# A change to a kernel

A Trainium2 kernel in Tile. Each change is traced through the code before it is run; then its result is given, and at the end why.

## The inputs

From the reference program:

~~~python
D_MODEL = 1024
BATCH = 1
SEQ = 2048
DEPTH = 2
DEC_BATCH = 8
DEC_SEQ = 8
PAST_LEN = 16384
PAGE_SIZE = 128
N_MIXERS = 2
N_LAYERS_A = (DEPTH + N_MIXERS - 1) // N_MIXERS
N_LAYERS_B = DEPTH // N_MIXERS
A_HEADS = 8
A_DK = 128
A_DV = 128
A_QK = A_HEADS * A_DK
A_VW = A_HEADS * A_DV
A_CONV_CH = 2 * A_QK + A_VW
CONV_W = 4
A_PROJ = A_CONV_CH + A_VW + 2 * A_HEADS
B_HEADS = 4
B_DK = 256
B_DV = 512
B_QK = B_HEADS * B_DK
B_VW = B_HEADS * B_DV
B_PROJ = 2 * B_QK + 2 * B_VW
CHUNK = 64
ROPE_BASE = 10000.0
EPS = 1e-6
F32 = jnp.float32
kernel_name = 'hybrid_gdn_retention_step'
_drawn_inputs = setup_inputs
def setup_inputs(seed: int = 0) -> dict:
    key = jax.random.key(seed)
    ks = jax.random.split(key, 16)
    nrm = jax.random.normal
    dt = jnp.exp(jax.random.uniform(ks[8], (N_LAYERS_A, A_HEADS), F32,
                                    math.log(1e-3), math.log(1e-1)))
    return {
        'x_prompt': nrm(ks[0], (BATCH, SEQ, D_MODEL), F32),
        'x_sample': nrm(ks[1], (DEC_BATCH, DEC_SEQ, D_MODEL), F32),
        'state_gdn_ssm': 0.1 * nrm(ks[2], (N_LAYERS_A, DEC_BATCH, A_HEADS, A_DK, A_DV), F32),
        'state_gdn_conv': nrm(ks[3], (N_LAYERS_A, DEC_BATCH, CONV_W - 1, A_CONV_CH), F32),
        'state_ret': 0.1 * nrm(ks[4], (N_LAYERS_B, DEC_BATCH, B_HEADS, B_DK, B_DV), F32),
        'norm_w': 1.0 + 0.02 * nrm(ks[5], (DEPTH, D_MODEL), F32),
        'w_in_a': nrm(ks[6], (N_LAYERS_A, D_MODEL, A_PROJ), F32) * D_MODEL ** -0.5,
        'conv_w_a': nrm(ks[7], (N_LAYERS_A, CONV_W, A_CONV_CH), F32) * CONV_W ** -0.5,
        'a_log_a': jnp.log(jax.random.uniform(ks[9], (N_LAYERS_A, A_HEADS), F32, 1.0, 16.0)),
        'dt_bias_a': dt + jnp.log(-jnp.expm1(-dt)),
        'onorm_a': 1.0 + 0.02 * nrm(ks[10], (N_LAYERS_A, A_DV), F32),
        'w_out_a': nrm(ks[11], (N_LAYERS_A, A_VW, D_MODEL), F32) * A_VW ** -0.5,
        'w_in_b': nrm(ks[12], (N_LAYERS_B, D_MODEL, B_PROJ), F32) * D_MODEL ** -0.5,
        'onorm_b': 1.0 + 0.02 * nrm(ks[13], (N_LAYERS_B, B_HEADS, B_DV), F32),
        'w_out_b': nrm(ks[14], (N_LAYERS_B, B_VW, D_MODEL), F32) * B_VW ** -0.5,
        'final_norm_w': 1.0 + 0.02 * nrm(ks[15], (D_MODEL,), F32),
    }
def setup_inputs(seed=0):
    import zlib
    import numpy as np
    out = dict(_drawn_inputs(seed))
    spreads = {}
    factors = {'onorm_a': 3.314, 'onorm_b': 6.04, 'final_norm_w': 2.848}
    for name, (base, spread) in spreads.items():
        noise = np.random.default_rng([zlib.crc32(name.encode()), seed]).standard_normal(out[name].shape)
        drawn = base * np.exp(spread * noise) if base else spread * noise
        out[name] = __import__('jax').numpy.asarray(drawn.astype(out[name].dtype))
    for name, factor in factors.items():
        out[name] = (out[name] * factor).astype(out[name].dtype)
    return out
~~~

## The kernel

This version passes the check below. Parts that the changes do not touch are left out, as marked.

~~~python
import math
from contextlib import ExitStack
import numpy as np
import concourse.bass as bass
import concourse.tile as tile
from concourse import mybir
from concourse._compat import with_exitstack
F32 = mybir.dt.float32
F32R = mybir.dt.float32r
AF = mybir.ActivationFunctionType
ALU = mybir.AluOpType
SEQ = 2048
D = 1024
NS = 64
AH = 8
BH = 4
EPS = 1e-6
TB = 512
PAST = 16384.0
_OUTS = lambda S: [
    ("yT", (D, S + NS)),
    ("ssm_p", (AH, 128, 128)),
# ... lines 23 to 28 left out
class _Pipe:
    def __init__(self):
        self.t = 0.0
        self.tasks = []
    def add(self, gen, prio, deps=(), lat=0.0):
        k = _Task(gen, prio, [d for d in deps if d is not None and not d.done], self.t + lat)
        self.tasks.append(k)
        return k
    def _runnable(self):
        return [k for k in self.tasks if all(d.done for d in k.deps)]
    def _step(self, k):
        try:
            k.ready = self.t + next(k.gen)
        except StopIteration:
            k.done = True
            self.tasks.remove(k)
    def pump(self):
        while True:
            c = [k for k in self._runnable() if k.ready <= self.t]
            if not c:
                return
            self._step(min(c, key=lambda k: (k.prio, k.ready)))
    def wait(self, *ks):
        for k in ks:
            while k is not None and not k.done:
                self.pump()
                if not k.done:
                    self.t = max(self.t, min(x.ready for x in self._runnable()))
    def drain(self):
        while self.tasks:
            self.wait(self.tasks[0])
class _Task:
    def __init__(self, gen, prio, deps, ready):
        self.gen, self.prio, self.deps, self.ready, self.done = gen, prio, deps, ready, False
@with_exitstack
def tile_hybrid(ctx: ExitStack, tc: tile.TileContext, a: dict, S: int):
    nc = tc.nc
    V, ACT, PL = nc.vector, nc.scalar, nc.gpsimd
    NB = S // TB
    SBO = 2
    XC = TB + NS
    pipe = _Pipe()
    def mm(out, lhsT, rhs, start=True, stop=True):
        ins = nc.tensor.matmul(out, lhsT, rhs, start=start, stop=stop)
        n = rhs.free_size()
        pipe.t += (max(0.4167 * n, 107.0) if rhs.dtype == F32R else max(1.667 * n, 110.0)) / 1000.0
        if PIN:
            tc.keep_in_program_order(ins)
    def tr(out, x):
        p = x.shape[0]
        ins = nc.tensor.transpose(out, x, ident[:p, :p])
        pipe.t += 0.11
        if PIN:
            tc.keep_in_program_order(ins)
    cst = ctx.enter_context(tc.tile_pool(name="cst", bufs=1))
    sb = ctx.enter_context(tc.tile_pool(name="sb", bufs=1))
    dr = ctx.enter_context(tc.tile_pool(name="dr", bufs=1, space=bass.MemoryType.DRAM))
    ab = ctx.enter_context(tc.tile_pool(name="ab", bufs=1))
    ps = ctx.enter_context(tc.tile_pool(name="ps", bufs=1, space=bass.MemoryType.PSUM))
    def pp(name):
        return ps.tile([128, 512], F32, tag="pp", bufs=3, name=name)
    def pf(name):
        return ps.tile([128, 512], F32, tag="f", bufs=2, name=name)
    def pc(name):
        return ps.tile([128, 512], F32, tag="c", bufs=2, name=name)
    def po(name):
        return ps.tile([128, 512], F32, tag="o", bufs=1, name=name)
    def until(task):
        while task is not None and not task.done:
            yield 0.3
    v3 = lambda t, b: t.rearrange("p (a b) -> p a b", b=b)
    blk = lambda t: t.rearrange("p (g s) -> p g s", s=32)[:, :, 0:8]
    oct_ = lambda t: t.rearrange("p (g s) -> p g s", s=8)
    x1p_d = dr.tile([D, S + NS], F32, name="x1p_d")
    x1_d = dr.tile([D, S + NS], F32, name="x1_d")
    def const(name, shape, src, pool=cst):
        t = pool.tile(list(shape), F32, name=name)
        nc.sync.dma_start(t, src)
        return t
    ident = const("ident", (128, 128), a["masks"][:, 0, :])
    ones = const("ones", (128, 128), a["masks"][:, 1, :])
    nw = const("nw", (128, 2, 8), a["norm_w"])
    fnw = const("fnw", (128, 8), a["fnw"])
    mhalf = cst.tile([128, 8], F32, name="mhalf")
    phalf = cst.tile([128, 8], F32, name="phalf")
    PL.memset(mhalf, -0.5)
    PL.memset(phalf, 0.5)
    ssB = cst.tile([128, NB, 4], F32, name="ssB")
    ssBs = cst.tile([64, 1], F32, name="ssBs")
    def wload(src):
        raw = sb.tile([128, 1024], F32, tag="wraw", bufs=2, name="wraw")
        nc.sync.dma_start(raw, src)
        w = sb.tile([128, 2, 1024], F32R, tag="w", bufs=2, name="w")
        ACT.copy(w[:, 0, :], raw)
        V.tensor_tensor(w[:, 1, :], raw, w[:, 0, :].bitcast(F32), op=ALU.subtract)
        return w
    def split(hi, lo, x):
        ACT.copy(hi, x)
        V.tensor_tensor(lo, x, hi.bitcast(F32), op=ALU.subtract)
    PASSES = ((0, 0), (0, 1), (1, 0))
    def proj(wk, xk, nk, width, name="pp"):
        ss = [(0, width)] if width <= 512 else [(0, width // 2), (width // 2, width)]
        pst = [pp(name) for _ in ss]
        for k in range(nk):
            for i, (wl, xl) in enumerate(PASSES):
                for (s, e), p in zip(ss, pst):
                    mm(p[:, : e - s], wk(k, wl), xk(k, xl)[:, s:e],
                       start=(k == 0 and i == 0), stop=(k == nk - 1 and i == 2))
            if k < nk - 1:
                pipe.pump()
        return [(p, s, e) for (s, e), p in zip(ss, pst)]
    def colproj2(srcs, xk, width):
        ws = [wload(c) for c in srcs]
        h = width // 2
        if width <= 512:
            pst = [[(pp("pp2"), 0, width)] for _ in srcs]
        else:
            pst = [[(pp("pp2"), 0, h), (pp("pp2"), h, width)], [(pp("pp2"), 0, h), (pc("pp2"), h, width)]]
        for k in range(8):
            for w, out in zip(ws, pst):
                for i, (wl, xl) in enumerate(PASSES):
                    for p, s, e in out:
                        mm(p[:, : e - s], w[:, wl, k * 128 : (k + 1) * 128], xk(k, xl)[:, s:e],
                           start=(k == 0 and i == 0), stop=(k == 7 and i == 2))
            if k < 7:
                pipe.pump()
        return pst
    def colproj(src, xk, width):
        w = wload(src)
        return proj(lambda k, wl: w[:, wl, k * 128 : (k + 1) * 128], xk, 8, width)
    def pieces(pst, lo, hi):
        out = []
        for p, s, e in pst:
            l, h = max(s, lo), min(e, hi)
            if l < h:
                out.append((p[:, l - s : h - s], l - lo, h - lo))
        return out
    def rstd_of(ms, out, rows, n):
        V.tensor_scalar(ms, ms, 1.0 / D, EPS, op0=ALU.mult, op1=ALU.add)
        PL.tensor_tensor(out, ms, mhalf[:rows, :n], op=ALU.pow)
    def bcast_rstd(r, rs, name):
        rb = sb.tile([128, XC], F32, tag="rb", name=name)
        p = pp("rbp")
        for c in range(4):
            dg = sb.tile([128, 128], F32, tag="dg", bufs=2, name="dg")
            V.tensor_scalar(dg, ident, r[:, c : c + 1], None, op0=ALU.mult)
            mm(p[:, c * 128 : (c + 1) * 128], ones, dg)
        ACT.copy(rb[:, :TB], p)
        if rs is not None:
            p = pp("rbs")
            dg = sb.tile([128, 128], F32, tag="dg", bufs=2, name="dgs")
            V.tensor_scalar(dg[:64, :64], ident[:64, :64], rs, None, op0=ALU.mult)
            mm(p[:, :NS], ones[:64, :], dg[:64, :64])
            ACT.copy(rb[:, TB:], p[:, :NS])
        return rb
    def build_xn(src, n, layer, rb, width):
        xn = []
        for k in range(8):
            xs = sb.tile([128, XC], F32, tag="xst", bufs=3, name="xs")
            nc.sync.dma_start(xs[:, :TB], src[k * 128 : (k + 1) * 128, n * TB : (n + 1) * TB])
            if width > TB:
                nc.sync.dma_start(xs[:, TB:], src[k * 128 : (k + 1) * 128, S : S + NS])
            t = sb.tile([128, XC], F32, tag="tmp", bufs=2, name="xt")
            V.scalar_tensor_tensor(t[:, :width], xs[:, :width], nw[:, layer, k : k + 1], rb[:, :width],
                                   op0=ALU.mult, op1=ALU.mult)
            x = sb.tile([128, 2, XC], F32R, tag=f"xn{k}", name=f"xn{k}")
            split(x[:, 0, :width], x[:, 1, :width], t[:, :width])
            xn.append(x)
        return xn
    sa = ExitStack()
    pa = sa.enter_context(tc.tile_pool(name="pa", bufs=1))
    dA = ctx.enter_context(tc.tile_pool(name="dA", bufs=2, space=bass.MemoryType.DRAM))
# ... lines 201 to 205 left out
    slot = const("slot", (128, 5), a["slot"], pa)
# ... lines 207 to 213 left out
    tail = pa.tile([128, 24, 3], F32, name="tail")
    PL.memset(tail, 0.0)
    CS = pa.tile([128, 24, NS], F32, name="CS")
    ZS = pa.tile([128, AH, NS], F32, name="ZS")
    OGS = pa.tile([128, AH, NS], F32, name="OGS")
    Sst = []
    for g in range(4):
        s = pa.tile([128, 2, 128], F32, name=f"Sst{g}")
        PL.memset(s, 0.0)
        Sst.append(s)
    stA = [None, None]
    def stats_A(n, samp, cs):
        if cs[0] == 0:
            stA[0] = sb.tile([128, 8], F32, tag="ss", bufs=2, name="ss")
            stA[1] = sb.tile([128, 8], F32, tag="rr", bufs=2, name="rr")
        ss, rr = stA
        for c in cs:
            xt = sb.tile([128, 1024], F32, tag="wraw", bufs=2, name="xnat")
            r0 = n * TB + c * 128
            nc.sync.dma_start(xt, a["x_nat"][r0 : r0 + 128, :])
            ACT.activation(xt, xt, AF.Square, accum_out=ss[:, c : c + 1])
        if cs[-1] == 3:
            rstd_of(ss[:, 0:4], rr[:, 0:4], 128, 4)
            if samp:
                xt = sb.tile([128, 1024], F32, tag="wraw", bufs=2, name="xnat")
                nc.sync.dma_start(xt[:64], a["x_nat"][S : S + NS, :])
                ACT.activation(xt[:64], xt[:64], AF.Square, accum_out=ss[:64, 4:5])
                rstd_of(ss[:64, 4:5], rr[:64, 4:5], 64, 1)
    def gates(ba, nq, samp, out):
        N8 = nq * 8
        def sm(name, keep=False):
            tag = ("s_" if samp and keep else "g_") + name
            return pa.tile([128, 4, 8], F32, tag=tag, bufs=1 if samp or not keep else 2, name=name)[:, :nq, :]
        fl = lambda t: t.rearrange("p q h -> p (q h)")
        bc = lambda t: t.unsqueeze(1).to_broadcast([128, nq, 8])
        yield 3.0
        gp = v3(pf("gp"), 128)
        for q in range(nq):
            tr(gp[:, q, :40], ba[:40, q * 128 : (q + 1) * 128])
        gt = pa.tile([128, 4, 40], F32, tag="gt", name="gt")[:, :nq, :]
        V.tensor_copy(gt, gp[:, :nq, :40])
        bb, aa = gt[:, :, 0:8], gt[:, :, 32:40]
        beta, xa, ax, e, u = sm("beta", True), sm("xa"), sm("ax"), sm("e"), sm("u")
        lu, nd, g = sm("lu"), sm("nd"), sm("g")
        V.tensor_tensor(xa, aa, bc(dtb), op=ALU.add)
# ... lines 259 to 266 left out
        V.scalar_tensor_tensor(lu, xa, 0.0, lu, op0=ALU.max, op1=ALU.add)
# ... lines 268 to 276 left out
        mm(gs[:, 1, :N8], onesS if samp else ones, fl(g))
        G, ks, eGl = sm("G", True), sm("ks", True), None
        V.tensor_copy(fl(G), gs[:, 0, :N8])
        V.tensor_tensor(fl(ks), gs[:, 1, :N8], fl(G), op=ALU.subtract)
        ACT.activation(ks, ks, AF.Exp)
        if not samp:
            eGl = sm("eGl", True)
            ACT.activation(fl(eGl), gs[:, 1, :N8], AF.Exp)
        yield 1.5
        gtp = pf("gtp")
        tr(gtp[:N8, :128], fl(G))
        gr = pa.tile([32, 128], F32, tag="gr", name="gr")
        V.tensor_copy(gr[:N8], gtp[:N8, :128])
        Gd = dA.tile([4, 8, 128], F32, tag="Gds" if samp else "Gd", name="Gd")
# ... lines 291 to 294 left out
    def norms(sq):
        npz = pf("npz")
        for u in range(8):
            mm(npz[:, u : u + 1], sq[:, u, :], ones[:, 0:1])
        n2 = pa.tile([128, 8], F32, tag="n2", bufs=2, name="n2")
        V.tensor_scalar(n2, npz[:, 0:8], EPS, None, op0=ALU.add)
        return n2
    def front_k(x, gt, nq, hsl, samp):
        nh = hsl.stop - hsl.start
        QK = x.QK
        u8 = lambda t: v3(t, nh)
        Gb = ab.tile([128, 8, 128], F32, tag="gd", bufs=2, name="Gb")
        for q in range(nq):
            nc.sync.dma_start(Gb[:, q * nh : (q + 1) * nh, :], gt["Gd"][q, hsl].partition_broadcast(128))
        dec = ab.tile([128, 8, 128], F32, tag="gd", bufs=2, name="dec")
# ... lines 310 to 312 left out
        rc = pa.tile([128, 8], F32, tag="rc", bufs=2, name="rc")
        V.reciprocal(rc, n2)
        Bv = pa.tile([128, 8], F32, tag="Bv", bufs=2, name="Bv")
        V.tensor_tensor(u8(Bv), gt["beta"][:, :, hsl], u8(rc), op=ALU.mult)
        nk = pa.tile([128, 8], F32, tag="nk", bufs=2, name="nk")
        PL.tensor_tensor(nk, n2, phalf, op=ALU.pow)
        kds = pa.tile([128, 8], F32, tag="kds", bufs=2, name="kds")
        V.tensor_tensor(u8(kds), gt["ks"][:, :, hsl], u8(Bv), op=ALU.mult)
        X = ab.tile([128, 8, 128], F32, tag="X", bufs=2, name="X")
# ... lines 322 to 336 left out
        if samp:
            x.el = pa.tile([128, 8, 4], F32, tag="el", name="el")
            V.tensor_copy(x.el.unsqueeze(3), Gb.rearrange("p u (g s) -> p u g s", s=32)[:, :, :, 7:8])
        x.X, x.dec, x.Gb, x.nk, x.kds = X, dec, Gb, nk, kds
    def front_x(x, samp):
        X = x.X
        sl = dA.tile([4, 8, 32, 32], F32, tag="sl", name="sl")
# ... lines 344 to 346 left out
        LP = ab.tile([128, 32, 32], F32, tag="LP", name="LP")
        VP = pa.tile([128, 32, 8], F32, tag="VP", name="VP")
# ... lines 349 to 352 left out
        for m in range(nst):
            n = nst - m
            ncol = m // 4 + 1
            tm = pa.tile([128, 256], F32, tag="tm", name="tm")
# ... lines 357 to 361 left out
        XP = pa.tile([128, 8, 32], F32, tag="XP", name="XP")
        ACT.copy(XP, VP.rearrange("p r c -> p c r"))
        sx = dA.tile([32, 8, 4, 32], F32, tag="sx", name="sx")
# ... lines 365 to 370 left out
        if samp:
            yield LAT_SUBS
            return
        VD = pa.tile([128, 8, 64], F32, tag="VD", name="VD")
        PL.memset(VD[0:32, :, 32:64], 0.0)
# ... lines 376 to 378 left out
        Pb = pa.tile([128, 8, 64], F32, tag="Pb", name="Pb")
# ... lines 380 to 407 left out
    def front_q(x):
        QK, dec, Gb, kds = x.QK, x.dec, x.Gb, x.kds
        Am = pa.tile([128, 8, 128], F32, tag="Am", name="Am")
        Kd = pa.tile([128, 8, 128], F32, tag="Kd", name="Kd")
# ... lines 412 to 414 left out
        eq = pa.tile([128, 8], F32, tag="eq", bufs=2, name="eq")
# ... lines 416 to 430 left out
    def front_v(x, VTq):
        vn = pa.tile([128, 8, 128], F32, tag="vn", name="vn")
        for q in range(2):
# ... lines 434 to 438 left out
            for u in range(4):
                tr(tp[:, u, :], VTu(u))
            V.tensor_tensor(vn[:, q4], tp, x.nk[:, q4].unsqueeze(2).to_broadcast([128, 4, 128]), op=ALU.mult)
            yield 1.0
        x.vn = vn
    posts = [None, None]
    def post(gen):
        posts.append(pipe.add(gen, 1, [posts[-1]]))
    def gdn_on(o, u0, x):
        ss = pa.tile([128, 2], F32, tag="oss", bufs=2, name="oss")
        on = pa.tile([128, 2, 128], F32, tag="on", bufs=2, name="on")
        for j in range(2):
            ACT.activation(on[:, j, :], o[:, j, :], AF.Square, scale=128.0 ** -0.5, accum_out=ss[:, j : j + 1])
        so = pa.tile([128, 2], F32, tag="so", bufs=2, name="so")
        PL.tensor_tensor(so, ss, x.eq[:, u0 : u0 + 2], op=ALU.add)
        PL.tensor_tensor(so, so, mhalf[:, :2], op=ALU.pow)
        V.tensor_tensor(on, o, so.unsqueeze(2).to_broadcast([128, 2, 128]), op=ALU.mult)
        return on
    def gdn_post(on, fin):
        yield LAT_O
        oT = v3(pc("oT"), 128)
        for j in range(2):
            tr(oT[:, j, :], on[:, j, :])
        fin(oT)
    def chain(n, g, x, Z, gt, OG):
        eGl = gt["eGl"]
        hsl = slice(2 * g, 2 * g + 2)
        S_ = Sst[g]
        QK, X, Am, Kd, vn = x.QK, x.X, x.Am, x.Kd, x.vn
        for c in range(4):
            u0 = 2 * c
            ks = v3(pc("ks")[:, :256], 128)
            for hh in range(2):
                mm(ks[:, hh, :], QK[:, u0 + hh, 0, :], S_[:, hh, :])
            cy = pa.tile([128, 2, 128], F32, tag="cy", name="cy")
            V.tensor_tensor(cy, vn[:, u0 : u0 + 2, :], ks, op=ALU.subtract)
            yield LAT_C
            yp = v3(pc("yp")[:, :256], 128)
            for hh in range(2):
                mm(yp[:, hh, :], X[:, u0 + hh, :], cy[:, hh, :])
            o = v3(po("o")[:, :256], 128)
            for hh in range(2):
                mm(o[:, hh, :], QK[:, u0 + hh, 1, :], S_[:, hh, :], start=(hh == 0), stop=False)
            V.tensor_tensor(S_, S_, eGl[:, c, hsl].unsqueeze(2).to_broadcast([128, 2, 128]), op=ALU.mult)
            y = pa.tile([128, 2, 128], F32, tag="y", name="y")
            ACT.copy(y, yp)
            yield LAT_C
            ds = v3(pc("ds")[:, :256], 128)
            for hh in range(2):
                mm(ds[:, hh, :], Kd[:, u0 + hh, :], y[:, hh, :])
            V.tensor_tensor(S_, S_, ds, op=ALU.add)
            for hh in range(2):
                mm(o[:, hh, :], Am[:, u0 + hh, :], y[:, hh, :], start=False, stop=(hh == 1))
            yield from until(posts[-2])
            on = gdn_on(o, u0, x)
            def fin(oT, c=c):
                og = pa.tile([128, 2, 128], F32, tag="og", bufs=2, name="og")
                tk = slice(c * 128, (c + 1) * 128)
                V.scalar_tensor_tensor(og, oT[:, 0:2], onA[:, 0:1], Z[:, :, tk], op0=ALU.mult, op1=ALU.mult)
                r = 2 * (g % 2)
                for j in range(2):
                    split(OG[r + j][:, 0, tk], OG[r + j][:, 1, tk], og[:, j, :])
# ... lines 501 to 504 left out
    def sample_qkv(s, x):
        QK = ab.tile([128, 8, 2, 128], F32, tag="QK", bufs=3, name="QKs")
        PL.memset(QK, 0.0)
        for u in range(8):
            half, h = u // 4, 4 * s + u % 4
            tok = slice(32 * half, 32 * half + 32)
            PL.tensor_copy(blk(QK[:, u, 1, :]), oct_(CS[:, h, tok]))
            PL.tensor_copy(blk(QK[:, u, 0, :]), oct_(CS[:, 8 + h, tok]))
        x.QK = QK
    def sample_v(s, q):
        VT = pa.tile([128, TB], F32, tag="acc", bufs=2, name="VTs")
        VT = v3(VT, 128)
        PL.memset(VT, 0.0)
        for u in range(4):
            PL.tensor_copy(blk(VT[:, u, :]), oct_(CS[:, 16 + 4 * s + u, 32 * q : 32 * q + 32]))
        return lambda u: VT[:, u, :]
    def chain_s(s, x):
        QK, X, Am, Kd, vn = x.QK, x.X, x.Am, x.Kd, x.vn
        for up in range(4):
# ... lines 524 to 528 left out
            for j in range(2):
                st = sb.tile([128, XC], F32, tag="xst", bufs=3, name="S4")
                st = v3(st[:, :TB], 128)
                nc.sync.dma_start(st, a["state_ssm"][bs, 4 * s + (u0 + j) % 4].rearrange("g k v -> k g v"))
                S4.append(st)
            yield 3.0
            ks = v3(pc("ks")[:, :256], 128)
            o = v3(po("o")[:, :256], 128)
            for j in range(2):
# ... lines 538 to 540 left out
                for b in range(4):
                    r = slice(32 * b, 32 * b + 32)
                    mm(o[r, j, :], QK[:, u0 + j, 1, r], S4[j][:, b, :], start=(j == 0), stop=False)
            cy = pa.tile([128, 2, 128], F32, tag="cy", name="cy")
            V.tensor_tensor(cy, vn[:, u0 : u0 + 2, :], ks, op=ALU.subtract)
            yield LAT_C
            yp = v3(pc("yp")[:, :256], 128)
            for j in range(2):
                mm(yp[:, j, :], X[:, u0 + j, :], cy[:, j, :])
            y = pa.tile([128, 2, 128], F32, tag="y", name="y")
            ACT.copy(y, yp)
            yield LAT_C
            for j in range(2):
                mm(o[:, j, :], Am[:, u0 + j, :], y[:, j, :], start=False, stop=(j == 1))
            yield from until(posts[-2])
            on = gdn_on(o, u0, x)
            for j in range(2):
                st = S4[j]
                ye = pa.tile([128, TB], F32, tag="acc", bufs=2, name="ye")
# ... lines 560 to 563 left out
                yield 1.0
                ds = v3(pc("dss"), 128)
                mm(ds, Kd[:, u0 + j, :], ye)
                V.tensor_tensor(st, st, ds, op=ALU.add)
                nc.sync.dma_start(a["ssm_s"][bs, 4 * s + (u0 + j) % 4].rearrange("g k v -> k g v"), st)
            def fin(oT, u0=u0, tok=tok):
                for j in range(2):
                    h = 4 * s + (u0 + j) % 4
                    V.scalar_tensor_tensor(oct_(OGS[:, h, tok]), blk(oT[:, j, :]), onA[:, 0:1],
                                           oct_(ZS[:, h, tok]), op0=ALU.mult, op1=ALU.mult)
            post(gdn_post(on, fin))
    def conv_tile(pst, ct, dst, samp):
        p = pa.tile([128, 3 + TB], F32, tag="cp", bufs=2, name="cp")
        acc = pa.tile([128, TB], F32, tag="acc", bufs=2, name="acc")
# ... lines 578 to 585 left out
        if samp:
            (ap, _, _), = pieces(pst, TB, XC)
            q = pa.tile([128, 8, 11], F32, tag="cps", name="cps")
# ... lines 589 to 591 left out
            as_ = pa.tile([128, 8, 8], F32, tag="as", name="as_")
# ... lines 593 to 597 left out
    def outproj_A(n, r, OG):
        width = XC if n == SBO else TB
        acc = pa.tile([128, XC], F32, tag="ssacc", name="ssacc") if r == 1 else None
# ... lines 601 to 603 left out
        for cp in range(4):
            w = wload(a["w_out_a"][r, cp])
            for ci in range(2):
                ct = 2 * cp + ci
                pst = proj(lambda k, wl: w[:, wl, (ci * 4 + k) * 128 : (ci * 4 + k + 1) * 128],
                           lambda k, xl: OG[k][:, xl, :], 4, width)
                rows = slice(ct * 128, (ct + 1) * 128)
                src = a["xT"] if r == 0 else x1p_d
                dst = x1p_d if r == 0 else x1_d
                xs = sb.tile([128, XC], F32, tag="xst", bufs=3, name="xr")
                nc.sync.dma_start(xs[:, :TB], src[rows, n * TB : (n + 1) * TB])
                if width > TB:
                    nc.sync.dma_start(xs[:, TB:], src[rows, S : S + NS])
                for p, s, e in pst:
                    V.tensor_tensor(xs[:, s:e], xs[:, s:e], p[:, : e - s], op=ALU.add)
# ... lines 619 to 626 left out
    def sqsum(acc, x, k):
        if k == 0:
            ACT.activation(acc, x, AF.Square)
        else:
            t = sb.tile([128, XC], F32, tag="tmp", bufs=2, name="sqt")
            t = t[:, : acc.shape[1]]
            ACT.activation(t, x, AF.Square)
            V.tensor_tensor(acc, acc, t, op=ALU.add)
    def colsum(acc, n, samp):
        p = pf("csum")
        for c in range(4):
            mm(p[:, c : c + 1], acc[:, c * 128 : (c + 1) * 128], ones[:, 0:1])
        V.tensor_copy(ssB[:, n, :], p[:, 0:4])
        if samp:
            mm(p[:64, 4:5], acc[:, TB:XC], ones[:, 0:1])
            V.tensor_copy(ssBs, p[:64, 4:5])
        yield 0.0
    pend = []
    groups = []
    stats_A(0, True, range(4))
    rb = bcast_rstd(stA[1], stA[1][:64, 4:5], "rbA")
    last = dict(fk=None, fx=None, fq=None, ch=None)
    def add_front(x, gt, nq, hsl, samp):
        x.fk = pipe.add(front_k(x, gt, nq, hsl, samp), 3, [x.g, last["fq"]], LAT_E)
        x.fx = pipe.add(front_x(x, samp), 2, [x.fk, last["fx"]])
        last["fx"] = x.fx
    def add_fq(x):
        x.fq = pipe.add(front_q(x), 4, [x.fk, last["ch"]], LAT_E)
        last["fq"] = x.fq
    for n in range(NB):
        samp = n == 0
        width = XC if samp else TB
        xn = build_xn(a["xT"], n, 0, rb, width)
        xk = lambda k, xl: xn[k][:, xl, :]
        first = None
        if samp:
            pst = colproj(a["w_ba"], xk, width)
        else:
            pst, first = colproj2([a["w_ba"], a["w_in_a"][8]], xk, width)
        ba = sb.tile([128, XC], F32, tag="tmp", bufs=2, name="ba")
        for ap, s, e in pieces(pst, 0, TB):
            V.tensor_copy(ba[:40, s:e], ap[:40])
        gt = {}
        gtask = pipe.add(gates(ba, 4, False, gt), 0)
        if samp:
            bas = pa.tile([64, 2, 4, 32], F32, tag="bas", name="bas")
# ... lines 673 to 675 left out
            gts = {}
            gtask_s = pipe.add(gates(bas.rearrange("p q g s -> p (q g s)"), 2, True, gts), 0, [gtask])
        for g in range(4):
            x = Grp()
            x.samp = False
            if len(groups) >= 2:
                pipe.wait(groups[-2].ch)
            groups.append(x)
            x.g = gtask
            x.QK = ab.tile([128, 8, 2, 128], F32, tag="QK", bufs=3, name="QK")
            QKv = x.QK.rearrange("p (c h) t d -> p c h t d", h=2)
            for hh in range(2):
                pst = first or colproj(a["w_in_a"][8 + 2 * g + hh], xk, width)
                first = None
                conv_tile(pst, 8 + 2 * g + hh, QKv[:, :, hh, 0, :], samp)
                pipe.pump()
            hsl = slice(2 * g, 2 * g + 2)
            add_front(x, gt, 4, hsl, False)
            for hh in range(2):
                pst = colproj(a["w_in_a"][2 * g + hh], xk, width)
                conv_tile(pst, 2 * g + hh, QKv[:, :, hh, 1, :], samp)
                pipe.pump()
            add_fq(x)
            if len(groups) >= 2:
                pipe.wait(groups[-2].fv)
            VT = pa.tile([128, 2, TB], F32, tag="VT", name="VT")
            for hh in range(2):
                pst = colproj(a["w_in_a"][16 + 2 * g + hh], xk, width)
                if g == 1 and n + 1 < NB:
                    stats_A(n + 1, False, [hh])
                conv_tile(pst, 16 + 2 * g + hh, v3(VT[:, hh, :], 128), samp)
                pipe.pump()
            x.fv = pipe.add(front_v(x, lambda q, VT=VT: lambda u: VT[:, u % 2, (2 * q + u // 2) * 128 : (2 * q + u // 2 + 1) * 128]),
                            4, [x.fq], LAT_E)
            if len(groups) >= 2:
                pipe.wait(groups[-2].ch)
                pipe.wait(posts[-1])
            Z = pa.tile([128, 2, TB], F32, tag="Z", name="Z")
            for hh in range(2):
                pst = colproj(a["w_in_a"][24 + 2 * g + hh], xk, width)
                if g == 1 and n + 1 < NB:
                    stats_A(n + 1, False, [2 + hh])
                    if hh == 1:
                        rb = bcast_rstd(stA[1], None, "rbA")
# ... lines 720 to 730 left out
            if g % 2 == 0:
                OG = [ab.tile([128, 2, XC], F32R, tag=f"OG{k}", name=f"OG{k}") for k in range(4)]
            x.ch = pipe.add(chain(n, g, x, Z, gt, OG), 0, [x.fv, x.fx, last["ch"]])
            last["ch"] = x.ch
            if g == 0 and n in (SBO - 1, SBO):
                y = Grp()
                y.samp = True
                s = n + 1 - SBO
                sample_qkv(s, y)
                y.g = gtask_s
                add_front(y, gts, 2, slice(4 * s, 4 * s + 4), True)
                add_fq(y)
                y.fv = pipe.add(front_v(y, lambda q, s=s: sample_v(s, q)), 4, [y.fq])
                y.ch = pipe.add(chain_s(s, y), 1, [y.fv, y.fx, last["ch"]])
                last["ch"] = y.ch
            if g % 2 == 1:
                pend.append((n, g // 2, OG, x.ch))
        if samp:
            nc.sync.dma_start(a["conv_s"], cst_in)
    def finish_A():
        while pend:
            pn, pr, pOG, ptask = pend.pop(0)
            pipe.wait(ptask)
            pipe.wait(posts[-1])
            outproj_A(pn, pr, pOG)
        pipe.drain()
        nc.sync.dma_start(a["conv_p"].rearrange("c p j -> p c j"), tail)
        sa.close()
    gam = a["gam"]
    B = Grp()
    def open_B():
        finish_A()
        pb = ctx.enter_context(tc.tile_pool(name="pb", bufs=1))
        B.pb = pb
        B.rmask = const("rmask", (128, 4, 128), a["rmask"], pb)
        B.rsc = const("rsc", (128, 4, 3), a["rsc"], pb)
        B.kms = const("kms", (64, 4, 8), a["kms"], pb)
        S23 = ab.tile([128, 2, 2, 512], F32, tag="QK", bufs=3, name="S23")
        B.S = [pb.tile([128, 2, 512], F32, name=f"Sr{h}") for h in range(2)] + [S23[:, 0], S23[:, 1]]
        B.xas = pb.tile([128, 8, NS], F32, name="xas")
        nc.sync.dma_start(B.xas, x1_d[:, S : S + NS].rearrange("(k p) t -> p k t", p=128))
    onB = const("onB", (128, 4, 4), a["onorm_b"])
    def rope(pair, c, sn, outs, lo, hi, v=lambda t: t):
        for (p0, s, e), (p1, _, _) in zip(pieces(pair[0], lo, hi), pieces(pair[1], lo, hi)):
            n = e - s
            for out, (f0, f1), op in ((outs[0], (c, sn), ALU.subtract), (outs[1], (sn, c), ALU.add)):
                t = [sb.tile([128, XC], F32, tag="tmp", bufs=2, name="rt")[:, :n] for _ in range(2)]
                V.tensor_tensor(t[0], p0, f0[:, s:e], op=ALU.mult)
                V.tensor_tensor(t[1], p1, f1[:, s:e], op=ALU.mult)
                V.tensor_tensor(out(s, e), v(t[0]), v(t[1]), op=op)
    def ret_on(o, h, col):
        pb = B.pb
        ss = pb.tile([128, 1], F32, tag="oss", bufs=2, name="oss")
        on = pb.tile([128, 512], F32, tag="on", name="on")
        ACT.activation(on, o, AF.Square, scale=512.0 ** -0.5, accum_out=ss)
        so = pb.tile([128, 1], F32, tag="so", bufs=2, name="so")
        PL.tensor_tensor(so, ss, B.rsc[:, h, col : col + 1], op=ALU.add)
        PL.tensor_tensor(so, so, mhalf[:, :1], op=ALU.pow)
        ACT.activation(on, o, AF.Copy, scale=so)
        return on
    def ret_post(on, fin):
        yield LAT_O
        oT = v3(pf("oT"), 128)
        for d in range(4):
            tr(oT[:, d, :], on[:, d * 128 : (d + 1) * 128])
        fin(oT)
    def ret_prompt(n, h, QR, KR, Vt, GT, OG):
        pb, S_ = B.pb, B.S[h]
        gC = float(gam[h] ** 128)
        for c in range(4):
# ... lines 801 to 805 left out
            Kt = pb.tile([128, 2, 256], F32R, tag="Kt", bufs=2, name="Kt")
# ... lines 807 to 812 left out
            A = pb.tile([128, 128], F32, tag="A", bufs=2, name="A")
            Ah = pb.tile([128, 2, 128], F32R, tag="Ah", bufs=2, name="Ah")
            V.tensor_tensor(A, ap, B.rmask[:, h, :], op=ALU.mult)
            split(Ah[:, 0], Ah[:, 1], A)
            yield 2.5
            o = pc("o")
            if not first:
                for k in range(2):
                    mm(o, QR[:, k, tk], S_[:, k, :], start=(k == 0), stop=False)
            for i, (al, vl) in enumerate(PASSES):
                mm(o, Ah[:, al], Vt[:, c, vl], start=(first and i == 0), stop=(i == 2))
# ... lines 824 to 833 left out
            def fin(oT, tk=tk):
                og = sb.tile([128, XC], F32, tag="tmp", bufs=2, name="og")
                og = v3(og[:, :TB], 128)
                V.tensor_tensor(og, oT, GT[:, :, tk], op=ALU.mult)
                for d in range(4):
                    split(OG[d][:, 0, tk], OG[d][:, 1, tk], og[:, d, :])
# ... lines 840 to 843 left out
    def ret_sample(h, QRs, KRs, Vsh, GTs, OG, rms):
        pb = B.pb
# ... lines 846 to 849 left out
        As = sb.tile([128, XC], F32, tag="tmp", bufs=2, name="As")[:64, :256]
        V.tensor_tensor(As, ap, rms, op=ALU.mult)
        Ash = pb.tile([64, 2, 256], F32R, tag="Ash", name="Ash")
# ... lines 853 to 856 left out
        kTs = pb.tile([64, 256], F32, tag="kTs", name="kTs")
        V.tensor_copy(kTs, kT[:64, :256])
        loads = []
        def load(i):
            st = pb.tile([128, 512], F32, tag="st", bufs=2, name="st")
            nc.sync.dma_start(st, a["state_ret"][i // 2, h, (i % 2) * 128 : (i % 2 + 1) * 128, :])
            loads.append(st)
        load(0)
        yield 3.0
        for half in range(2):
            o = pc("os")
            for i, (al, vl) in enumerate(PASSES):
                mm(o, Ash[:, al, half * 128 : (half + 1) * 128], Vsh[:, vl], start=(i == 0), stop=False)
            for b4 in range(4):
                b = half * 4 + b4
                r = slice(32 * b4, 32 * b4 + 32)
                Kt = pb.tile([64, 2, 256], F32R, tag="Kt", bufs=2, name="Kts")
# ... lines 874 to 876 left out
                for k in range(2):
# ... lines 878 to 881 left out
                    mm(o[r], QRs[:, k, half * 128 + 32 * b4 : half * 128 + 32 * b4 + 32], st,
                       start=False, stop=(k == 1))
                    p = po("ps") if k == 0 else pf("ps")
                    for i, (al, vl) in enumerate(PASSES):
# ... lines 886 to 890 left out
            def fin(oT, half=half):
                og = pb.tile([128, 4, 32], F32, tag="ogs", name="ogs")
                V.tensor_tensor(og.rearrange("p d (g t) -> p d g t", t=8),
                                oT.rearrange("p d (g s) -> p d g s", s=32)[:, :, :, 0:8],
                                GTs[:, :, 32 * half : 32 * half + 32].rearrange("p d (g t) -> p d g t", t=8),
                                op=ALU.mult)
                cs = slice(TB + 32 * half, TB + 32 * half + 32)
                for d in range(4):
                    split(OG[d][:, 0, cs], OG[d][:, 1, cs], og[:, d, :])
            post(ret_post(on, fin))
    def outproj_B(h, OG, xa, width, acc):
        sacc = B.pb.tile([128, 256], F32, tag="rms", name="sacc")[:, :NS] if h == 0 and width > TB else None
        for cp in range(4):
            w = wload(a["w_out_b"][h, cp])
            for ci in range(2):
                ct = 2 * cp + ci
                pst = proj(lambda k, wl: w[:, wl, (ci * 4 + k) * 128 : (ci * 4 + k + 1) * 128],
                           lambda k, xl: OG[k][:, xl, :], 4, width)
                for p, s, e in pieces(pst, 0, TB):
                    V.tensor_tensor(xa[:, ct, s:e], xa[:, ct, s:e], p, op=ALU.add)
# ... lines 911 to 920 left out
    def final(n, xa, acc):
        p = pf("csum")
        ss = sb.tile([128, 8], F32, tag="ss", bufs=2, name="ss")
        rr = sb.tile([128, 8], F32, tag="rr", bufs=2, name="rr")
        for c in range(4):
            mm(p[:, c : c + 1], acc[:, c * 128 : (c + 1) * 128], ones[:, 0:1])
        V.tensor_copy(ss[:, 0:4], p[:, 0:4])
        rstd_of(ss[:, 0:4], rr[:, 0:4], 128, 4)
        yield 3.0
        rb = bcast_rstd(rr, None, "rbF")
# ... lines 931 to 934 left out
    def final_s(acc):
        pb = B.pb
        p = pf("csums")
        ss = sb.tile([128, 8], F32, tag="ss", bufs=2, name="ss")[:64, :1]
        rr = sb.tile([128, 8], F32, tag="rr", bufs=2, name="rr")[:64, :1]
        mm(p[:64, 0:1], acc, ones[:, 0:1])
        V.tensor_copy(ss, p[:64, 0:1])
        rstd_of(ss, rr, 64, 1)
        yield 3.0
        dg = sb.tile([128, 128], F32, tag="dg", bufs=2, name="dgs")
# ... lines 945 to 948 left out
        rb = pb.tile([128, 2, NS], F32, tag="KRs", name="rbS")[:, 0]
# ... lines 950 to 953 left out
    def ret_rb(n):
        ss = sb.tile([128, 8], F32, tag="ss", bufs=2, name="ss")
        rr = sb.tile([128, 8], F32, tag="rr", bufs=2, name="rr")
        V.tensor_copy(ss[:, 0:4], ssB[:, n, :])
        rstd_of(ss[:, 0:4], rr[:, 0:4], 128, 4)
        V.tensor_copy(ss[:64, 4:5], ssBs)
        rstd_of(ss[:64, 4:5], rr[:64, 4:5], 64, 1)
        return bcast_rstd(rr, rr[:64, 4:5], "rbB")
    pendB = []
    css = cst.tile([128, 2, NS], F32, name="css")
# ... lines 964 to 967 left out
    def flush_B():
        (pn, ph, pOG, pxa, pw, ptask) = pendB.pop(0)
        pipe.wait(ptask)
        pipe.wait(posts[-1])
        acc = sb.tile([128, XC], F32, tag="rb", name="facc") if ph == 3 else None
        outproj_B(ph, pOG, pxa, pw, acc)
        if ph == 3:
            return pipe.add(final(pn, pxa, acc), 2, lat=2.0)
        return ftask
    for n in range(NB):
        xk = lambda k, xl: xn[k][:, xl, :]
        for h in range(4):
            start = n == 0 and h == 0
            samp = (3 - h) * NB // 4 == n
            width = XC if samp else TB
            pb = None if start else B.pb
            if start:
                pipe.wait(groups[-3].ch)
            GT = ab.tile([128, 4, TB], F32, tag="QK", bufs=3, name="GT")
            if samp:
                QRs = pb.tile([128, 2, 256], F32, tag="QRs", name="QRs")
                KRs = pb.tile([128, 2, NS], F32, tag="KRs", name="KRs")
                GTs = pb.tile([128, 4, NS], F32, tag="GTs", name="GTs")
                PL.memset(QRs, 0.0)
                rms = pb.tile([64, 256], F32, tag="rms", name="rms")
                nc.sync.dma_start(rms, a["rms"][:, h, :])
            ahead = []
            for d in range(4):
                if h == 0 and d == 0:
                    ahead = colproj2([a["w_qkg"][16 + 4 * h + j] for j in range(2)], xk, width)
                pst = ahead.pop(0) if ahead else colproj(a["w_qkg"][16 + 4 * h + d], xk, width)
                for p, s, e in pieces(pst, 0, TB):
                    ACT.activation(GT[:, d, s:e], p, AF.Silu)
                V.tensor_scalar(GT[:, d, :], GT[:, d, :], onB[:, h, d : d + 1], None, op0=ALU.mult)
                if samp:
                    (p, _, _), = pieces(pst, TB, XC)
                    ACT.activation(GTs[:, d, :], p, AF.Silu)
                    V.tensor_scalar(GTs[:, d, :], GTs[:, d, :], onB[:, h, d : d + 1], None, op0=ALU.mult)
                pipe.pump()
            for kind in range(2):
                pair = []
                for j in range(2):
                    pair.append(colproj(a["w_qkg"][kind * 8 + 2 * h + j], xk, width))
                    pipe.pump()
                if start and kind == 0:
                    pipe.wait(groups[-2].ch)
                    pipe.wait(groups[-1].fq)
                    pipe.wait(groups[-1].fx)
                if h == 0 and kind == 0:
                    cs = ab.tile([128, 2, TB], F32, tag="LP", name="cs")
                    nc.sync.dma_start(cs, a["rope"][:, :, n * TB : (n + 1) * TB])
                dst = ab.tile([128, 2, TB], F32, tag=("X", "gd")[kind], bufs=2, name=("QR", "KR")[kind])
                rope(pair, cs[:, 0], cs[:, 1], [(lambda s, e, j=j: dst[:, j, s:e]) for j in range(2)], 0, TB)
                if kind == 0:
                    QR = dst
                else:
                    KR = dst
                if samp:
                    if kind == 0:
                        f = [(lambda s, e, j=j: QRs[:, j].rearrange("p (b s) -> p b s", s=32)[:, :, 0:8])
                             for j in range(2)]
                        rope(pair, css[:, 0], css[:, 1], f, TB, XC, oct_)
                    else:
                        rope(pair, css[:, 0], css[:, 1], [(lambda s, e, j=j: KRs[:, j, s:e]) for j in range(2)], TB, XC)
                pipe.pump()
            if start:
                open_B()
                pb = B.pb
            if h == 3 and n + 1 < NB:
                rb = ret_rb(n + 1)
            pipe.wait(lastret)
            Vt = pb.tile([128, 4, 2, 512], F32R, tag="Vt", name="Vt")
            pv = [pp("pv"), pp("pv"), pp("pv"), pc("pv")]
            pvs = po("pvs") if samp else None
            for kp in range(4):
                w = wload(a["w_v"][h, kp])
                for kk in range(2):
                    k = 2 * kp + kk
                    wk = slice(kk * 512, (kk + 1) * 512)
                    for i, (xl, wl) in enumerate(PASSES):
                        for c in range(4):
                            mm(pv[c], xn[k][:, xl, c * 128 : (c + 1) * 128], w[:, wl, wk],
                               start=(k == 0 and i == 0), stop=(k == 7 and i == 2))
                        if samp:
                            mm(pvs[:64], xn[k][:, xl, TB:XC], w[:, wl, wk],
                               start=(k == 0 and i == 0), stop=(k == 7 and i == 2))
                    pipe.pump()
            for c in range(4):
                split(Vt[:, c, 0], Vt[:, c, 1], pv[c])
            if samp:
                Vsh = pb.tile([64, 2, 512], F32R, tag="Vsh", name="Vsh")
                split(Vsh[:, 0], Vsh[:, 1], pvs[:64])
            if h == 3 and n + 1 < NB:
                nxt = build_xn(x1_d, n + 1, 1, rb, XC)
            end = n == NB - 1 and h == 3
            if pendB and not end:
                ftask = flush_B()
            if h == 0:
                pipe.wait(ftask)
                xa = pb.tile([128, 8, TB], F32, tag="xa", name="xa")
                for k in range(8):
                    rows = slice(k * 128, (k + 1) * 128)
                    nc.sync.dma_start(xa[:, k, :], x1_d[rows, n * TB : (n + 1) * TB])
            if end:
                OG = [sb.tile([128, 2, XC], F32R, tag=f"xn{k}", name=f"OG{k}") for k in range(4)]
            else:
                OG = [ab.tile([128, 2, XC], F32R, tag=f"OG{k}", name=f"OG{k}") for k in range(4)]
            lastret = pipe.add(ret_prompt(n, h, QR, KR, Vt, GT, OG), 0, [lastret], 2.0)
            if samp:
                lastret = pipe.add(ret_sample(h, QRs, KRs, Vsh, GTs, OG, rms), 0, [lastret])
            pendB.append((n, h, OG, xa, width, lastret))
        if n + 1 < NB:
            xn = nxt
    while pendB:
        flush_B()
    pipe.drain()
PIN = False
LAT_E = 5.0
LAT_SUB = 32.0
LAT_SUBS = 12.0
LAT_M = 1.5
LAT_C = 1.5
LAT_O = 4.0
LAT_ST = 3.5
def _consts(S):
    i = np.arange(128)
    f = np.float32
    same = (i[:, None] // 32) == (i[None, :] // 32)
    up = i[:, None] <= i[None, :]
    masks = np.zeros((128, 7, 128), f)
    masks[:, 0] = np.eye(128, dtype=f)
    masks[:, 1] = 1.0
    masks[:, 2] = np.where(up, 0.0, -1e30)
    masks[:, 3] = np.where(up & same, 0.0, -1e30)
    masks[:, 4] = up
    masks[:, 5] = up & same
    masks[:, 6] = same
    slot = np.zeros((128, 5), f)
    slot[i, i // 32] = 1.0
    slot[:, 4] = (i % 32) < 8
    vinit = np.zeros((128, 32, 8), f)
    r = np.arange(32)
    for s in range(4):
        for c in range(8):
            vinit[32 * s : 32 * s + 32, 4 * c + s, c] = 1.0
    lg = np.log(f(1.0) - f(2.0) ** (f(-5.0) - np.arange(4, dtype=f))).astype(np.float64)
    gam = np.exp(lg)
    rmask = np.zeros((128, 4, 128), f)
    rsc = np.zeros((128, 4, 3), f)
    kms = np.zeros((64, 4, 8), f)
    rms = np.zeros((64, 4, 256), f)
    j = np.arange(64)
# ... lines 1120 to 1132 left out
    pos = np.concatenate([np.arange(S, dtype=f), np.tile(f(PAST) + np.arange(8, dtype=f), 8)])
    ang = (pos[None, :] * inv[:, None]).astype(f).astype(np.float64)
    rope = np.stack([np.cos(ang), np.sin(ang)], 1).astype(f)
    return dict(masks=masks, slot=slot, vinit=vinit, rmask=rmask, rsc=rsc, kms=kms, rms=rms, rope=rope), gam
def kernel(**inputs):
    import concourse.bacc as _bacc
    from concourse.bass_utils import run_bass_kernel_spmd as _run
    S = SEQ
# ... lines 1141 to 1144 left out
    wia = g["w_in_a"][0]
    ktile = lambda w: w.reshape(8, 128, -1, 128).transpose(2, 1, 0, 3)
    w_ba = np.zeros((D, 128), np.float32)
    w_ba[:, 0:8] = wia[:, 4096:4104]
# ... lines 1149 to 1153 left out
    arrays = dict(
# ... lines 1155 to 1157 left out
        w_out_a=g["w_out_a"][0].reshape(2, 4, 128, 4, 2, 128).transpose(0, 3, 2, 4, 1, 5).reshape(2, 4, 128, 1024),
        w_qkg=ktile(wqkg).reshape(32, 128, 1024),
        w_v=wv.transpose(3, 0, 2, 1, 4).reshape(4, 4, 128, 1024),
        w_out_b=g["w_out_b"][0].reshape(4, 4, 128, 4, 2, 128).transpose(0, 3, 2, 4, 1, 5).reshape(4, 4, 128, 1024),
# ... lines 1162 to 1170 left out
    )
    nc = _bacc.Bacc("TRN2", target_bir_lowering=False, num_devices=1)
    feed, aps = {}, {}
    for k, v in arrays.items():
        v = np.ascontiguousarray(v)
        feed["in_" + k] = v
        aps[k] = nc.dram_tensor("in_" + k, v.shape, mybir.dt.from_np(v.dtype), kind="ExternalInput").ap()
    for k, shape in _OUTS(S):
        aps[k] = nc.dram_tensor("out_" + k, shape, F32, kind="ExternalOutput").ap()
# ... lines 1180 to 1184 left out
    y = np.ascontiguousarray(yT.T)
    return (
        y[:S].reshape(1, S, D),
        y[S:].reshape(8, 8, D),
# ... lines 1189 to 1196 left out
~~~

## The check

Each version is built for the chip and then run in the instruction-level simulator with its race detector on. The run must end, and the outputs must be finite and agree with the reference within bounds. A version can fail by a data race, a semaphore race, a deadlock, NaN or inf, wrong values, a read of memory that it has not written, or a refusal by the build. The simulator fills memory that was never written with NaN and refuses most reads of bytes that still belong to an earlier tile. Tile gives a tile its slot at its first write; tiles of one tag take their slots in the order in which the code first writes them, while other ready work may be reordered; a deadlock over slots is found when the kernel is built.

## Change 1, to the kernel above

~~~diff
--- before.py
+++ after.py
@@ -126,9 +126,9 @@
         ACT.copy(hi, x)
         V.tensor_tensor(lo, x, hi.bitcast(F32), op=ALU.subtract)
     PASSES = ((0, 0), (0, 1), (1, 0))
-    def proj(wk, xk, nk, width, name="pp"):
+    def proj(wk, xk, nk, width, second=pp):
         ss = [(0, width)] if width <= 512 else [(0, width // 2), (width // 2, width)]
-        pst = [pp(name) for _ in ss]
+        pst = [pp("pp"), second("pp")][: len(ss)]
         for k in range(nk):
             for i, (wl, xl) in enumerate(PASSES):
                 for (s, e), p in zip(ss, pst):
@@ -153,9 +153,9 @@
             if k < 7:
                 pipe.pump()
         return pst
-    def colproj(src, xk, width):
+    def colproj(src, xk, width, second=pp):
         w = wload(src)
-        return proj(lambda k, wl: w[:, wl, k * 128 : (k + 1) * 128], xk, 8, width)
+        return proj(lambda k, wl: w[:, wl, k * 128 : (k + 1) * 128], xk, 8, width, second)
     def pieces(pst, lo, hi):
         out = []
         for p, s, e in pst:
@@ -1007,7 +1007,7 @@
             for kind in range(2):
                 pair = []
                 for j in range(2):
-                    pair.append(colproj(a["w_qkg"][kind * 8 + 2 * h + j], xk, width))
+                    pair.append(colproj(a["w_qkg"][kind * 8 + 2 * h + j], xk, width, (pp, pc)[j]))
                     pipe.pump()
                 if start and kind == 0:
                     pipe.wait(groups[-2].ch)
@@ -1081,7 +1081,7 @@
     while pendB:
         flush_B()
     pipe.drain()
-PIN = False
+PIN = True
 LAT_E = 5.0
 LAT_SUB = 32.0
 LAT_SUBS = 12.0
~~~

### Trace

1. Hunks in order.
 - `proj` loses `name`, gains `second=pp`. `pst = [pp("pp"), second("pp")][: len(ss)]` always makes two PSUM tiles and keeps one when `width <= 512`.
 - `colproj` passes `second` through.
 - The qk projections pass `(pp, pc)[j]`: the second piece of j = 1 moves from tag "pp" (3 banks) to tag "c" (2 banks).
 - `PIN = True`: every `mm` and `tr` is kept in program order on TensorE.

2. Callers. `outproj_A` and `outproj_B` call `proj(..., 4, width)` with no `name`, so `second` stays `pp`. `bcast_rstd` and `colproj2` do not use `proj`. No string reaches `second`.

3. Spare tile at width 512: `[:1]` drops it and nothing writes it. A tile takes its slot at its first write, so it takes no bank. Whether the builder objects to an untouched tile is not shown; no printed rule makes it do so.

4. Operands at width XC = 576: pieces are 288 columns, 1152 bytes, within one 2 KiB bank. The "c" tile is also `[128, 512]` F32, read by VectorE in `rope`. The Trainium skill (PSUM) allows one PSUM tensor input per VectorE instruction; `V.tensor_tensor(t[0], p0, f0[:, s:e]...)` has one, since `f0` is SBUF. Legal.

5. Would pinning deadlock the qk pair? `samp` holds when `(3 - h) * 4 // 4 == n`: (0,3), (1,2), (2,1), (3,0). Four pieces stay live until `rope`. All in "pp" with three banks, piece 4 at k = 0 would precede piece 3's last k in pinned order, while a bank comes free only after `rope` reads pieces 1 and 3: a cycle. Now the pieces are pp, pp, pp, pc, so piece 4 has its own bank. At kind 1 the first tiles wait only for kind 0's `rope`, all of whose matmuls are earlier. Closed by `(pp, pc)[j]`.

6. Can the held "c" tile starve a pumped task? At (0,3) the pumps run `ret_prompt(0,2)`, which takes `pc("o")`, one chunk at a time; `[lastret]` serialises ret tasks. The held tile plus one `o` makes two, matching `bufs=2`, with slots taken from a free pool. `ret_post` uses `pf`. Lines 801-812 and 824-833 are left out, so their PSUM tags are unknown. `ret_sample` runs during the following head, whose width is 512, where no "c" tile is held by `proj`.

7. `pv` holds three "pp" and one "c" under pumps. `pipe.wait(lastret)` precedes it, so no ret task wants "c". `final` needs "pp" in `bcast_rstd`; `flush_B` comes after the `pv` splits, and `if h == 0: pipe.wait(ftask)` finishes it before the next projections. `final_s` is partly left out.

8. `colproj2` wide, at (3,0): pp, pp, pp, pc, all opened at k = 0. Their reads follow in d = 0 and d = 1 before another `colproj`. One `o` fits beside the "c" tile.

9. Phase A under pinning. `chain` closes each "c" tile before yielding: `ks` by `cy`, `yp` by `ACT.copy(y, yp)`, `ds` by the S update. `o` alone holds the single "o" bank across yields, and `last["ch"]` serialises its holders, `chain_s` included. At n = 0, g = 1 the wide Z projection holds two "pp" while `rbp` takes the third. Its reader is `ACT.copy(rb[:, :TB], p)`, which needs no later matmul.

10. SBUF slots freed by matmuls. "QK" has three: at n = 1 the sample tile joins groups 3 and 4, and group 2 ended by `pipe.wait(groups[-2].ch)`. Group 5 waits for group 3. Group 6 waits for group 4; group 7 waits for group 5, whose chain follows the sample's. "X" has two: the fifth group's `fk` depends on `y.fq`, itself behind group 4's chain. "Am", "Kd" and "vn" have one each; `fq` depends on the prior `ch` and `fv` on `fq`. `on` with two is guarded by `until(posts[-2])`. The releasing matmuls precede in program order.

11. Phase B start: `GT` waits for `groups[-3].ch`, QR for `groups[-2].ch`, KR for `groups[-1].fq`, cs for `fx`. Later, `flush_B` waits for `ptask` and `posts[-1]`, so GT two heads back is read out. `w` has two slots, and its earlier readers are earlier matmuls.

12. Values: each piece keeps its `start` and `stop` flags and has its own bank, so accumulation groups do not mix. Pinning only adds order.

13. Weighing: no printed line closes a cycle. The riskiest access is the fourth wide qk piece in "c" under pinned order, closed by `o` being the only other printed holder of that tag. The residue is hidden `ret_prompt` tiles and the untouched spare tile; failure there would be a deadlock over the former or a refusal of the latter, at build. The forecast is a pass.

Verdict before the run: it passes the check (chance of passing: 77 in 100).

### Result

The version passed the check.

## Why change 1 passed

A near version deadlocked:

~~~text
DeadlockException: Deadlock detected!
Tile dg_19219 (needed by I-19220, InstTensorScalarPtr from kernel.py::174) is waiting for a slot of tag 'dg' (without tag= or offset=, a tile's tag is its name) of pool 'sb' (bufs=2); all of that tag's slots are held by dg_19213, dg_19216.
Tile cs_20070 (needed by I-20071, InstDMACopy from kernel.py::1018) is waiting for a slot of tag 'LP' of pool 'ab' (bufs=1); all of that tag's slots are held by cs_16557.
Tile QRs_21503 (needed by I-21506, InstMemset from kernel.py::991) is waiting for a slot of tag 'QRs' (without tag= or offset=, a tile's tag is its name) of pool 'pb' (bufs=1); all of that tag's slots are held by QRs_18469.
[cut]
~~~

From that version to this one:

~~~diff
--- before.py
+++ after.py
@@ -127,7 +127,7 @@
         V.tensor_tensor(lo, x, hi.bitcast(F32), op=ALU.subtract)
     PASSES = ((0, 0), (0, 1), (1, 0))
-    def proj(wk, xk, nk, width, name="pp"):
+    def proj(wk, xk, nk, width, second=pp):
         ss = [(0, width)] if width <= 512 else [(0, width // 2), (width // 2, width)]
-        pst = [pp(name) for _ in ss]
+        pst = [pp("pp"), second("pp")][: len(ss)]
         for k in range(nk):
             for i, (wl, xl) in enumerate(PASSES):
@@ -154,7 +154,7 @@
                 pipe.pump()
         return pst
-    def colproj(src, xk, width):
+    def colproj(src, xk, width, second=pp):
         w = wload(src)
-        return proj(lambda k, wl: w[:, wl, k * 128 : (k + 1) * 128], xk, 8, width)
+        return proj(lambda k, wl: w[:, wl, k * 128 : (k + 1) * 128], xk, 8, width, second)
     def pieces(pst, lo, hi):
         out = []
@@ -1008,5 +1008,5 @@
                 pair = []
                 for j in range(2):
-                    pair.append(colproj(a["w_qkg"][kind * 8 + 2 * h + j], xk, width))
+                    pair.append(colproj(a["w_qkg"][kind * 8 + 2 * h + j], xk, width, (pp, pc)[j]))
                     pipe.pump()
                 if start and kind == 0:
~~~

The place that could most easily have broken is the wide query and key pair. With `width` at 576 each `colproj` opens two PSUM tiles, and all four stay live until `rope` reads them. Tag "pp" has `bufs=3`.

With `second=pp`, the fourth piece needs a bank that only `rope` frees. `rope` zips the pieces and needs the first pieces of both projections complete. `proj` interleaves the pieces, so in pinned order the fourth piece's first matmul stands before the last matmuls of the third. That is a cycle: the matmul waits for the bank, the bank for `rope`, `rope` for matmuls queued behind. `colproj(..., width, (pp, pc)[j])` sends the fourth piece to tag "c", and the pair fits as pp, pp, pp, pc.

The near version differs only in these lines, and its build found a deadlock. The printed part of the message names SBUF tags 'dg', 'LP' and 'QRs', not a PSUM tag, and is cut. Those waits are likely downstream: `dg` slots are held by tiles whose matmuls sit behind the stuck one. The deciding rule is in the code: three "pp" slots, and program order from `tc.keep_in_program_order(ins)`. Before the change `PIN = False` left the scheduler free to finish the third piece first.

On a chip. No chip run of this version is shown, and a pass in the simulator leaves that open.

The trace in hindsight. Step 5 decided it: four live pieces against three "pp" banks, with the cycle closed by `(pp, pc)[j]`. Step 13's "only other printed holder" of tag "c" holds only while the fourth piece is live: `pc("os")` and `pc("pv")` take that tag at other times. The wide trips recount as (0,3), (1,2), (2,1), (3,0), and 288 columns make 1152 bytes. The pass settles step 3's doubt about the untouched spare tile: the build accepts it. It also settles that the hidden tiles of `ret_prompt` and `final_s`, left open in steps 6 and 7, starve nothing in this build. Step 6's claim that one `o` fits beside the held tile rested on those left-out lines.

To carry over. When matmuls are pinned to program order, count the PSUM tiles of each tag that stay live until a joint reader, at the widest width. Where they outnumber the tag's slots, check that the last tile's first matmul does not precede a matmul that this reader needs.
